# A change to a kernel

A Trainium2 kernel in Tile. Each change is traced through the code before it is run; then its result is given, and at the end why.

## The inputs

From the reference program:

~~~python
D_MODEL = 1024
BATCH = 1
SEQ = 1024
DEPTH = 1
DEC_BATCH = 8
DEC_SEQ = 16
PAST_LEN = 256
CHUNK = 64
Q_BLOCK = 2 * CHUNK
HEAD_DIM = 64
H_R = 8
H_F = 8
W_R = H_R * HEAD_DIM
W_F = H_F * HEAD_DIM
DECAY_LORA = 64
AAA_LORA = 64
GATE_LORA = 128
R_COLS = 3 * W_R + DECAY_LORA + AAA_LORA + GATE_LORA
F_COLS = 3 * W_F + H_F
G_COLS = 2 * D_MODEL
P_TOT = R_COLS + F_COLS + G_COLS
SPLIT_R = [W_R, 2 * W_R, 3 * W_R, 3 * W_R + DECAY_LORA, 3 * W_R + DECAY_LORA + AAA_LORA]
D_FF = -(-8 * D_MODEL // (3 * 256)) * 256
EPS = 1e-6
GN_EPS = 64e-5
SCALE = HEAD_DIM ** -0.5
kernel_name = "rwkv7_fox_gated_streaming_step"
_drawn_inputs = setup_inputs
def setup_inputs(seed: int = 0) -> dict:
    key = jax.random.key(seed)
    ks = iter(jax.random.split(key, 40))
    nrm = lambda shape, scale: jax.random.normal(next(ks), shape, jnp.float32) * scale
    uni = lambda shape, lo, hi: jax.random.uniform(next(ks), shape, jnp.float32, lo, hi)
    return {
        'x_prompt': nrm((BATCH, SEQ, D_MODEL), 1.0),
        'x_sample': nrm((DEC_BATCH, DEC_SEQ, D_MODEL), 1.0),
        'cache_fox_k': nrm((DEPTH, DEC_BATCH, PAST_LEN, H_F, HEAD_DIM), 1.0),
        'cache_fox_v': nrm((DEPTH, DEC_BATCH, PAST_LEN, H_F, HEAD_DIM), 1.0),
        'cache_fox_logf': jax.nn.log_sigmoid(3.0 + nrm((DEPTH, DEC_BATCH, PAST_LEN, H_F), 1.0)),
        'state_rwkv': nrm((DEPTH, DEC_BATCH, H_R, HEAD_DIM, HEAD_DIM), 0.5),
        'state_shift': nrm((DEPTH, DEC_BATCH, 1, R_COLS), 1.0),
        'norm1_g': 1.0 + nrm((DEPTH, D_MODEL), 0.1),
        'w_in': nrm((DEPTH, D_MODEL, P_TOT), D_MODEL ** -0.5),
        'rwkv_mu': uni((DEPTH, R_COLS), 0.0, 1.0),
        'rwkv_w0': uni((DEPTH, W_R), -6.5, -1.5),
        'rwkv_w2': nrm((DEPTH, DECAY_LORA, W_R), 0.1),
        'rwkv_a0': nrm((DEPTH, W_R), 0.1),
        'rwkv_a2': nrm((DEPTH, AAA_LORA, W_R), 0.5 * AAA_LORA ** -0.5),
        'rwkv_g2': nrm((DEPTH, GATE_LORA, W_R), GATE_LORA ** -0.5),
        'rwkv_k_k': 0.85 + nrm((DEPTH, W_R), 0.05),
        'rwkv_k_a': 1.0 + nrm((DEPTH, W_R), 0.05),
        'rwkv_r_k': nrm((DEPTH, H_R, HEAD_DIM), 0.1),
        'rwkv_lnx_g': 1.0 + nrm((DEPTH, W_R), 0.1),
        'rwkv_lnx_b': nrm((DEPTH, W_R), 0.01),
        'fox_bf': 3.0 + nrm((DEPTH, H_F), 0.5),
        'p_a': nrm((DEPTH, W_R, D_MODEL), W_R ** -0.5),
        'p_b': nrm((DEPTH, W_F, D_MODEL), W_F ** -0.5),
        'w_out': nrm((DEPTH, D_MODEL, D_MODEL), D_MODEL ** -0.5),
        'norm2_g': 1.0 + nrm((DEPTH, D_MODEL), 0.1),
        'w_gate': nrm((DEPTH, D_MODEL, D_FF), D_MODEL ** -0.5),
        'w_up': nrm((DEPTH, D_MODEL, D_FF), D_MODEL ** -0.5),
        'w_down': nrm((DEPTH, D_FF, D_MODEL), D_FF ** -0.5),
        'final_g': 1.0 + nrm((D_MODEL,), 0.1),
    }
def setup_inputs(seed=0):
    import zlib
    import numpy as np
    out = dict(_drawn_inputs(seed))
    spreads = {}
    factors = {'cache_fox_logf': 2.822, 'rwkv_lnx_b': 8.0}
    for name, (base, spread) in spreads.items():
        noise = np.random.default_rng([zlib.crc32(name.encode()), seed]).standard_normal(out[name].shape)
        drawn = base * np.exp(spread * noise) if base else spread * noise
        out[name] = __import__('jax').numpy.asarray(drawn.astype(out[name].dtype))
    for name, factor in factors.items():
        out[name] = (out[name] * factor).astype(out[name].dtype)
    return out
~~~

## The kernel

This version passes the check below. Parts that the changes do not touch are left out, as marked.

~~~python
import math
from contextlib import ExitStack
import concourse.bass as bass
import concourse.tile as tile
from concourse import mybir
from concourse._compat import with_exitstack
F32 = mybir.dt.float32
F32R = mybir.dt.float32r
BF16 = mybir.dt.bfloat16
AF = mybir.ActivationFunctionType
ALU = mybir.AluOpType
AX = mybir.AxisListType
PSUM = bass.MemoryType.PSUM
DRAM = bass.MemoryType.DRAM
P = 128
DM = 1024
NK = DM // P
SEQ = 1024
NB = 8
DT = 16
PAST = 256
NT = SEQ + NB * DT
NTT = NT // P
G = 384
NG = NT // G
# ... lines 26 to 29 left out
DFF = 2816
NF = DFF // P
# ... lines 32 to 37 left out
UT = 192
NUN = NT // UT
# ... lines 40 to 44 left out
NLO = 2
# ... lines 46 to 48 left out
def hybrid_kernel(ctx: ExitStack, tc: tile.TileContext, d, o):
    nc = tc.nc
    V, S, T, GP = nc.vector, nc.scalar, nc.tensor, nc.gpsimd
    mult, add, sub = ALU.mult, ALU.add, ALU.subtract
    def dma(out, in_):
        return nc.sync.dma_start(out, in_)
    def dma2(out, in_):
        nc.scalar.dma_start(out, in_)
    def pool(name, bufs=1, space=None, side=None, stack=ctx):
        kw = {}
        if space is not None:
            kw["space"] = space
        if side is not None:
            kw["side"] = side
        return stack.enter_context(tc.tile_pool(name=name, bufs=bufs, reuse_waits="tile", **kw))
    dram = pool("dram", 1, DRAM)
    u_s = dram.tile([RC, NT], F32, name="u_s")
    q_s = dram.tile([WR, NT], F32, name="q_s")
    k_s = dram.tile([WR, NT], F32, name="k_s")
    v_s = dram.tile([NT, WR], F32, name="v_s")
    g_s = dram.tile([2 * DM, NT], F32, name="g_s")
    oa_s = dram.tile([WR, NT], F32, name="oa_s")
# ... lines 71 to 76 stand in the diff
    ident = const.tile([P, P], F32, name="ident")
    GP.memset(ident, 0.0)
    GP.affine_select(out=ident, in_=ident, compare_op=ALU.not_equal, fill=1.0, base=0,
                     pattern=[[-1, P]], channel_multiplier=1)
    epsb = const.tile([P, 1], F32, name="epsb")
    GP.memset(epsb, EPS)
    def row_gain(pl, src, name):
        t_ = pl.tile([P, DM], F32, name=name, bufs=1)
        dma(t_, src.broadcast_to([P, DM]))
        return t_
    def xrow(i):
        if i < 8:
            return d["x_prompt"][0, i * P:(i + 1) * P, :]
        return d["x_sample"].rearrange("b t m -> (b t) m")
    def rstd_of(xt, junk):
        ss = small.tile([P, 1], F32, tag="ss", name="ss")
        S.activation(junk, xt, AF.Square, accum_out=ss)
        rs = small.tile([P, 1], F32, tag="rs", name="rs")
        S.activation(rs, ss, AF.Sqrt, scale=1.0 / DM, bias=epsb)
# ... lines 96 to 98 left out
    def norm_T(xt, hn, gbt, i, hi, lo, psp, pstag):
        rr = rstd_of(xt, hn)
        V.scalar_tensor_tensor(hn, in0=xt, scalar=rr, in1=gbt, op0=mult, op1=mult)
        turned(hn, i, hi, lo, psp, pstag)
    def turned(hn, i, hi, lo, psp, pstag):
        g, j = i // 3, (i % 3) * P
        for q in range(2):
            ps = psp.tile([P, 4, P], F32, tag=pstag, name="psn")
            for kk in range(4):
                k = 4 * q + kk
                T.transpose(ps[:, kk, :], hn[:, k * P:(k + 1) * P], ident)
            hs = hi[g][:, 4 * q:4 * q + 4, j:j + P]
            S.copy(hs, ps)
            V.tensor_tensor(lo[g][:, 4 * q:4 * q + 4, j:j + P], ps, hs.bitcast(F32), op=sub)
    raw_pool = []
    def load_w(wp, src, K, M, name, c0=0, hi=None, lo=None, eng=V):
        raw = (raw_pool or [wp])[0].tile([P, K, M], F32, tag="wraw", name="raw_" + name, bufs=wp_raw)
        dma(raw, src)
        if hi is None:
            hi = wp.tile([P, K, M], F32R, tag="hi", name="hi_" + name)
            lo = wp.tile([P, K, M], F32R, tag="lo", name="lo_" + name)
        S.copy(hi[:, :, c0:c0 + M], raw)
        eng.tensor_tensor(lo[:, :, c0:c0 + M], raw, hi[:, :, c0:c0 + M].bitcast(F32), op=sub)
        return hi, lo
    def mm3(ps, wh, wl, xh, xl, nk, k0=0, k1=None):
        for k in range(k0, nk if k1 is None else k1):
            T.matmul(ps, wh(k), xh(k), start=(k == 0), stop=False)
            T.matmul(ps, wh(k), xl(k), start=False, stop=False)
            r = T.matmul(ps, wl(k), xh(k), start=False, stop=(k == nk - 1))
        return r
    st1 = ExitStack()
    wp_raw = 1
    par = pool("par", 1, side="left", stack=st1)
    sth = ExitStack()
    hp = pool("hp", 1, side="right", stack=sth)
    wp1 = pool("wp1", 2, side="right", stack=sth)
    h_hi = [hp.tile([P, NK, G], F32R, name=f"hh{g}") for g in range(NG)]
    h_lo = [hp.tile([P, NK, G], F32R, name=f"hl{g}") for g in range(NG)]
    psg = pool("psg", 3, PSUM, side="right", stack=sth)
    stg = pool("stg", 2, side="right", stack=sth)
# ... lines 139 to 144 left out
    def parameters(pl):
        prow = pl.tile([46, P], F32, name="prow", bufs=1)
        r0 = 0
        for nm in ("rwkv_mu", "rwkv_w0", "rwkv_a0", "rwkv_k_k", "rwkv_k_a", "rwkv_lnx_g", "rwkv_lnx_b", "rwkv_r_k"):
            a = d[nm]
            a = a[0].rearrange("h e -> (h e)") if len(a.shape) == 3 else a[0]
            n = a.shape[0] // P
            dma(prow[r0:r0 + n, :], a.rearrange("(n p) -> n p", p=P))
            pcol[nm] = r0
            r0 += n
        sh_in = pl.tile([14 * NB, P], F32, name="sh_in", bufs=1)
        dma(sh_in, d["state_shift"][0, :, 0, :].rearrange("b (c p) -> (b c) p", p=P))
        pps = psg.tile([P, 512], F32, tag="gm", name="pps")
        T.transpose(pps[:, :r0], prow[:r0, :], ident[:r0, :r0])
        V.tensor_copy(prm[:, :r0], pps[:, :r0])
        V.tensor_scalar(omu, prm[:, 0:14], -1.0, 1.0, op0=mult, op1=add)
        V.tensor_scalar(oka, prm[:, pcol["rwkv_k_a"]:pcol["rwkv_k_a"] + 4], -1.0, 1.0, op0=mult, op1=add)
        shps = psg.tile([P, 512], F32, tag="gm", name="shps")
        T.transpose(shps[:, :14 * NB], sh_in, ident[:14 * NB, :14 * NB])
        V.tensor_copy(shT.rearrange("p c b -> p b c"), shps[:, :14 * NB].rearrange("p (b c) -> p b c", b=NB))
    def pc(nm, i):
        return prm[:, pcol[nm] + i:pcol[nm] + i + 1]
    pending = []
    emitted = set()
    def need(*items):
        while any(it not in emitted for it in items):
            D(1)
    def flush():
        while pending:
            pending.pop(0)()
    def w_in_tile(c0, M):
        return load_w(wp1, d["w_in"][0, :, c0:c0 + M].rearrange("(k p) m -> p k m", p=P), NK, M, f"c{c0}", eng=GP)
    ahead = []
    def gemm_fm(c0, M, evac, done=None):
        w = []
        cur = []
        ahead.append(lambda: w or w.extend(w_in_tile(c0, M)))
        def piece(g, q):
            if g == 0 and q == 0:
                ahead.pop(0)()
                if ahead and not first:
                    ahead[0]()
            if q == 0:
                cur[:] = [psg.tile([P, 512], F32, tag="gm", name="gm")]
            ps = cur[0]
            hi, lo = w
            newest[:] = [mm3(ps[:M, :G], lambda k: hi[:, k, :], lambda k: lo[:, k, :],
                             lambda k: h_hi[g][:, k, :], lambda k: h_lo[g][:, k, :], NK, q, q + 1)]
# ... lines 193 to 202 left out
        for _ in range(n):
            if fq:
                fq.pop(0)()
    def rwkv_tile(ct):
        mu, om = prm[:, ct:ct + 1], omu[:, ct:ct + 1]
        prev = []
        def evac(g, ps):
# ... lines 210 to 217 left out
            if g < 2:
                prev.append(par.tile([P, 1], F32, tag="cv", name="cv", bufs=4))
# ... lines 220 to 237 left out
    first = []
# ... lines 239 to 241 left out
    with tc.tile_pool(name="ph0", bufs=3, reuse_waits="tile", side="left") as ph0:
        g1B = None
        for i in range(NTT):
# ... lines 245 to 250 left out
            hn = ph0.tile([P, DM], F32, tag="hn", name="hn")
# ... lines 252 to 272 left out
    for h0 in (0, 64):
# ... lines 274 to 327 left out
    def W(us):
# ... lines 329 to 341 left out
    def unit_load(u_):
# ... lines 343 to 349 left out
        for ct in (12, 13):
            t_ = rp.tile([P, UT], F32, tag=f"lo{ct}", name=f"lo{ct}", bufs=NLO)
# ... lines 352 to 354 left out
    def prologue(u_, us, out):
# ... lines 356 to 359 left out
        kk = tt_()
# ... lines 361 to 364 left out
        for z in range(2):
            pw, pa_ = ms(), ms()
            for y in (2 * z, 2 * z + 1):
                cs = slice((y % 2) * UT, (y % 2 + 1) * UT)
                T.matmul(pw[:, cs], lw[0:64, y * P:(y + 1) * P], LT[0:64, :], start=True, stop=True)
                T.matmul(pa_[:, cs], lw[64:128, y * P:(y + 1) * P], LT[64:128, :], start=True, stop=True)
            for y in (2 * z, 2 * z + 1):
                cs = slice((y % 2) * UT, (y % 2 + 1) * UT)
# ... lines 373 to 375 left out
        for gs in HALF:
# ... lines 377 to 379 left out
        S.activation(kk, kk, AF.Exp, scale=-0.5)
        yield
        V.tensor_tensor(kk, kr, kk, op=mult)
# ... lines 383 to 386 left out
        V.tensor_tensor_scan(dd, rmask, sw, 0.0, op0=mult, op1=add)
# ... lines 388 to 394 left out
        V.tensor_tensor(sw, dd, sw, op=sub)
        e3 = tt_()
        S.activation(e3, dd, AF.Exp, scale=KAPPA)
        e1 = sw
        S.activation(e1, sw, AF.Exp, scale=-KAPPA)
        e2 = dd
        S.activation(e2, dd, AF.Exp, scale=-KAPPA)
# ... lines 402 to 412 left out
        for y in range(4):
            gs = slice(y * UT, (y + 1) * UT)
            V.tensor_scalar(k2[:, gs], a[:, gs], pc("rwkv_k_a", y), oka[:, y:y + 1], op0=mult, op1=add)
        V.tensor_tensor(uk, k2, uk, op=mult)
        k2 = uk
        V.tensor_tensor(a, a, e3, op=mult)
        rk = tt_()
        for y in range(4):
            gs = slice(y * UT, (y + 1) * UT)
# ... lines 422 to 424 left out
        for gs in HALF:
# ... lines 426 to 428 left out
        out.update(kk=kk, a=a, k2=k2, e1=e1, e2=e2, e3=e3, bv=bv, dmn=dmn, sc=sc, scs=scs)
    def epilogue(u_, yT, bv, LG):
        sq = tt_()
        for gs in HALF:
# ... lines 433 to 437 left out
        for gs in HALF:
# ... lines 439 to 441 left out
        S.activation(sq, sq, AF.Exp, scale=-0.5)
        V.tensor_tensor(yT, yT, sq, op=mult)
        for y in range(4):
            gs = slice(y * UT, (y + 1) * UT)
            V.tensor_scalar(yT[:, gs], yT[:, gs], pc("rwkv_lnx_g", y), pc("rwkv_lnx_b", y), op0=mult, op1=add)
        V.tensor_tensor(yT, yT, bv, op=add)
        yield
        for z, gs in enumerate(HALF):
# ... lines 450 to 454 left out
    def rwkv_unit(u_, us, nu, pre, last):
# ... lines 456 to 458 left out
        kk, a, k2, e1, e2, e3, bv, dmn, sc, scs = (
            pre[n] for n in ("kk", "a", "k2", "e1", "e2", "e3", "bv", "dmn", "sc", "scs"))
        nxt_pre, nxt, nus = {}, [], None
        def step(g):
            for x in g:
                next(x, None)
# ... lines 465 to 491 left out
        def masked(dst, src, c0, hs, eng=V):
# ... lines 493 to 517 left out
        for q in range(4):
            qs = slice(32 * q, 32 * q + 32)
            t0 = 32 * (q % 2)
# ... lines 521 to 525 left out
        X = inv_tile()
# ... lines 527 to 529 left out
        for s in range(15):
            n, m = 15 - s, s + 1
            tmp = rp.tile([P, P], F32, tag="tmp", name="tmp", bufs=2)
# ... lines 533 to 564 left out
        ps = ms()
# ... lines 566 to 572 left out
        ps, ps1 = ms(), ms()
# ... lines 574 to 586 left out
        for q, qs in enumerate(QS):
            t0 = 32 * (q % 2)
# ... lines 589 to 592 left out
        ps = ms()
# ... lines 594 to 598 left out
        for h0 in (0, 64):
            hi(S.copy, p1[h0 + 32:h0 + 64, :], ps[h0 + 32:h0 + 64, :NC12 * 32])
        W(1.5)
        ps = ms()
# ... lines 603 to 606 left out
        for h0 in (0, 64):
# ... lines 608 to 748 left out
    def forget_tile():
        x = lfp.tile([P, NTT * 8], F32, name="fx")
        e = lfp.tile([P, NTT * 8], F32, name="fe")
        y = lfp.tile([P, NTT * 8], F32, name="fy")
        def evac(g, ps):
# ... lines 754 to 756 left out
            def later():
                pt = psg.tile([P, 512], F32, tag="gm", name="lfps")
# ... lines 759 to 762 left out
        def finish():
# ... lines 764 to 776 left out
    def qkv_tile(kind, ct):
        c0 = FC0 + {"q": 0, "k": WR, "v": 2 * WR}[kind] + ct * P
        def evac(g, ps):
# ... lines 780 to 788 left out
            def later():
                pt = psg.tile([P, 3, P], F32, tag="gm", name="pt")
                for j in range(3):
                    T.transpose(pt[:, j, :], s_[:, j * P:(j + 1) * P], ident)
                t_ = stg.tile([P, 3, P], F32, tag="tg", name="tg")
# ... lines 794 to 823 left out
        for _ in prologue(0, us, pre):
# ... lines 825 to 830 left out
        for _ in last[0]:
# ... lines 832 to 836 left out
    shr = rp.tile([P, P], F32, tag="tmp", name="shr", bufs=2)[0:126, :]
# ... lines 838 to 844 left out
    stf = ExitStack()
    psf = pool("psf", 1, PSUM, side="left", stack=stf)
    with tc.tile_pool(name="cum", bufs=1, reuse_waits="tile", side="left") as fp:
        lr = fp.tile([8, SEQ], F32, name="lr8")
        for x in range(2):
            ps = psf.tile([P, 512], F32, tag="pt", name="lrp", bufs=2)
# ... lines 851 to 856 left out
        V.tensor_tensor_scan(cc, one, lr, 0.0, op0=mult, op1=add)
# ... lines 858 to 861 left out
        V.tensor_tensor(cl, cc, ch, op=sub)
# ... lines 863 to 883 left out
        kr = fx.tile([P, SEQ], F32, tag="raw", name=f"kr{h}", bufs=4)
# ... lines 885 to 890 left out
        qr = fx.tile([P, SEQ], F32, tag="raw", name=f"qr{h}", bufs=4)
# ... lines 892 to 897 left out
        qx = fx.tile([68, SEQ], F32, tag="raw", name=f"qx{h}", bufs=4)
# ... lines 899 to 901 left out
        kx = fx.tile([68, SEQ], F32, tag="raw", name=f"kx{h}", bufs=4)
# ... lines 903 to 910 left out
    def prompt_scores(i, ka, kb, qa, qb):
# ... lines 912 to 914 left out
        pt_ = fx.tile([P, 512 * nb], F32, tag=f"pp{nb}", name="pp", bufs=5)
        nm = fx.tile([P, nb], F32, tag=f"nm{nb}", name="nm", bufs=3)
        parts = []
        for b in range(nb):
            k0, k1 = b * 512, min(n, (b + 1) * 512)
# ... lines 920 to 935 left out
        for b, (ps, k0, k1, w) in enumerate(parts):
# ... lines 937 to 946 left out
    def prompt_pv(h, g, pts, vv, fill):
        ops = psf.tile([P, 512], F32, tag="o", name="ops", bufs=1)
# ... lines 949 to 951 left out
            ps = psf.tile([P, 512], F32, tag="pt", name="ptp", bufs=2)
# ... lines 953 to 973 left out
    def sample_constants():
# ... lines 975 to 977 left out
        for hf in range(2):
            dma(lfc[:, :, hf, :], d["cache_fox_logf"][0].rearrange("b (x p) h -> p b x h", p=P)[:, :, hf, :])
        for nm, src in (("c", lfc), ("n", lf[:, 8, :])):
            fh = fsc.tile(list(src.shape), F32R, name="lfh" + nm)
            fl = fsc.tile(list(src.shape), F32R, name="lfl" + nm)
            V.tensor_copy(fh, src)
            V.tensor_tensor(fl, src, fh.bitcast(F32), op=sub)
            lfq.append((fh, fl))
        GP.memset(qblk, 0.0)
        for c in range(4):
            for y in range(2):
                hs = slice(64 * y, 64 * y + 64)
                GP.tensor_copy(qblk[hs, c, :, y * DT:(y + 1) * DT], qn[hs, c, :].rearrange("p (b t) -> p b t", t=DT))
        tmp = fsc.tile([P, 512], F32, name="trt")
        GP.memset(tmp, 1.0)
        GP.memset(tmp[:, 384:512], 0.0)
        GP.affine_select(out=tmp[:, 256:384], in_=tmp[:, 256:384], compare_op=ALU.is_gt, fill=0.0, base=0,
                         pattern=[[-1, P]], channel_multiplier=1)
        GP.tensor_copy(trb, tmp)
# ... lines 997 to 1001 left out
        GP.memset(tmp[0:DT, :], 0.0)
        GP.affine_select(out=tmp[0:DT, 0:240], in_=tmp[0:DT, 0:240], compare_op=ALU.is_ge, fill=NEG, base=-112,
                         pattern=[[1, 240]], channel_multiplier=0)
        GP.affine_select(out=tmp[0:DT, 0:240], in_=tmp[0:DT, 0:240], compare_op=ALU.is_ge, fill=NEG, base=112,
                         pattern=[[-1, 240]], channel_multiplier=1)
        GP.tensor_copy(band, tmp[0:DT, 0:240])
        GP.tensor_copy(sel, ident[:DT, :DT].unsqueeze(1).broadcast_to([DT, 8, DT]))
    def branch_a(ct):
        w, cur = [], []
        def piece(g, q):
            cs = slice(ct * P, (ct + 1) * P)
            if g == 0 and q == 0:
                raw = pa.tile([P, 4, P], F32, tag="raw", name="raw_a", bufs=3)
                dma(raw, d["p_a"][0, :, cs].rearrange("(k p) m -> p k m", p=P))
                hi = pa.tile([P, 4, P], F32R, tag="hi", name="hi_a", bufs=3)
                lo = pa.tile([P, 4, P], F32R, tag="lo", name="lo_a", bufs=3)
                S.copy(hi, raw)
                GP.tensor_tensor(lo, raw, hi.bitcast(F32), op=sub)
                w[:] = [hi, lo]
            hi, lo = w
            oh, ol = oa[g]
            gsl = g_s[cs, g * G:(g + 1) * G]
            if q == 0:
                t_ = pa.tile([P, G], F32, tag="gt", name="ga", bufs=4)
                dma(t_, gsl)
                ps = psm.tile([P, 512], F32, tag="p", name="pm", bufs=3 - n_x)
                cur[:] = [t_, ps]
            t_, ps = cur
            newest[:] = [mm3(ps[:, :G], lambda k: hi[:, k, :], lambda k: lo[:, k, :],
# ... lines 1031 to 1033 left out
            V.tensor_tensor(t_, t_, ps[:, :G], op=mult)
            dma2(gsl, t_)
        return [lambda g=g, q=q: piece(g, q) for g in range(NG) for q in range(2)]
# ... lines 1037 to 1041 left out
    sta, stm = ExitStack(), ExitStack()
    nxt = head_load(0)
    for h in range(8):
        hd = nxt
        for g in range(2):
            pts = [prompt_scores(4 * g + j, *hd[:4]) for j in range(4)]
            prompt_pv(h, g, pts, *hd[4:], ())
            if g == 0 and h < 7:
                with tc.issue_after(turns[-2].ins) if h else ExitStack():
                    nxt = head_load(h + 1)
# ... lines 1052 to 1057 left out
        if h == raw_h:
            raw_pool.append(fx)
            wp_raw = 2
        if h == fox_h - 1:
            D(len(fq))
            flush()
            sth.close()
            fsc = pool("fsc", 1, side="right", stack=stm)
            psm = pool("psm", 1, PSUM, side="right", stack=stm)
            psx.append(pool("psx", 1, PSUM, side="right", stack=sta))
# ... lines 1068 to 1077 left out
            pa = pool("pa", 1, side="right", stack=sta)
            for x in range(NG):
                raw = pa.tile([P, 4, G], F32, tag="oraw", name="oraw", bufs=1)
                dma(raw, oa_s.rearrange("(k p) t -> p k t", p=P)[:, :, x * G:(x + 1) * G])
                hi = pa.tile([P, 4, G], F32R, name=f"oah{x}")
                lo = pa.tile([P, 4, G], F32R, name=f"oal{x}")
                S.copy(hi, raw)
                GP.tensor_tensor(lo, raw, hi.bitcast(F32), op=sub)
                oa.append((hi, lo))
            for ct in range(8):
                fq += branch_a(ct)
        if h == fox_h:
            sample_constants()
    D(len(fq))
    stx.close()
    sta.close()
# ... lines 1094 to 1101 stand in the diff
        return act.tile([P, NK, G], F32R, tag="act", name=name)
    def branch_b(g):
        w = G if g < 2 else SEQ - 2 * G
        raw = mo.tile([P, 4, G], F32, tag="oraw", name="oraw", bufs=1)
        GP.dma_start(raw[:, :, 0:w], ob_s.rearrange("(k p) t -> p k t", p=P)[:, :, g * G:g * G + w])
        hi = mo.tile([P, 4, G], F32R, tag="oh", name=f"obh{g}", bufs=2)
        lo = mo.tile([P, 4, G], F32R, tag="ol", name=f"obl{g}", bufs=2)
        S.copy(hi[:, :, 0:w], raw[:, :, 0:w])
        V.tensor_tensor(lo[:, :, 0:w], raw[:, :, 0:w], hi[:, :, 0:w].bitcast(F32), op=sub)
        if g == 2:
            S.copy(hi[:, :, w:], oT)
            V.tensor_tensor(lo[:, :, w:], oT, hi[:, :, w:].bitcast(F32), op=sub)
        m_hi[g], m_lo[g] = act_tile(f"mh{g}"), act_tile(f"ml{g}")
        ob[g] = (hi, lo)
    ob = {}
    m_hi, m_lo = [None] * NG, [None] * NG
    loads = []
    def merge(g):
        w, cur = [], []
        def piece(ct, q):
            if ct == 0 and q == 0:
                branch_b(g)
            if ct % 2 == 0 and q == 0:
                hi = wp2.tile([P, 4, 2 * P], F32R, tag="hi", name="hi_p")
                lo = wp2.tile([P, 4, 2 * P], F32R, tag="lo", name="lo_p")
                raw = wp2.tile([P, 4, 2 * P], F32, tag="wraw", name="raw_p", bufs=wp_raw)
                loads[:] = [dma(raw, d["p_b"][0, :, ct * P:(ct + 2) * P].rearrange("(k p) m -> p k m", p=P))]
                S.copy(hi, raw)
                GP.tensor_tensor(lo, raw, hi.bitcast(F32), op=sub)
                w[:] = [hi, lo]
            hi, lo = w
            cs = slice((ct % 2) * P, (ct % 2 + 1) * P)
            oh, ol = ob[g]
            if q == 0:
                gb = mo.tile([P, G], F32, tag="gt", name="gb", bufs=3)
                dma(gb, g_s[DM + ct * P:DM + (ct + 1) * P, g * G:(g + 1) * G])
                ta = mo.tile([P, G], F32, tag="ta", name="ta", bufs=3)
                dma(ta, g_s[ct * P:(ct + 1) * P, g * G:(g + 1) * G])
                ps = psm.tile([P, 512], F32, tag="p", name="pm", bufs=3 - n_x)
                cur[:] = [gb, ta, ps]
            gb, ta, ps = cur
            mm3(ps[:, :G], lambda k: hi[:, k, cs], lambda k: lo[:, k, cs],
# ... lines 1144 to 1147 left out
            V.tensor_tensor(gb, gb, ta, op=add)
            S.copy(m_hi[g][:, ct, :], gb)
            V.tensor_tensor(m_lo[g][:, ct, :], gb, m_hi[g][:, ct, :].bitcast(F32), op=sub)
        return [lambda ct=ct, q=q: piece(ct, q) for ct in range(8) for q in range(2)]
    def stream(b):
        kc = fs.tile([P, 2, WR], F32, tag="kc", name="kc", bufs=2)
        vc = fs.tile([P, 2, WR], F32, tag="vc", name="vc", bufs=2)
        with tc.issue_after(loads[0].ins) if loads and b > 1 else ExitStack():
            dma(kc, d["cache_fox_k"][0, b].rearrange("(x p) h e -> p x (h e)", p=P))
            dma(vc, d["cache_fox_v"][0, b].rearrange("(x p) h e -> p x (h e)", p=P))
        kcT = fs.tile([P, 4, 256], F32, tag="kcT", name="kcT", bufs=2)
        for c2 in range(2):
            ps = psf.tile([P, 512], F32, tag="pt", name="kps", bufs=2)
            for c in range(2):
                for x in range(2):
                    T.transpose(ps[:, (2 * c + x) * P:(2 * c + x + 1) * P],
                                kc[:, x, (2 * c2 + c) * P:(2 * c2 + c + 1) * P], ident)
            S.copy(kcT[:, 2 * c2:2 * c2 + 2, :], ps.rearrange("p (c t) -> p c t", c=2))
# ... lines 1166 to 1180 left out
        nm = fs.tile([P, 1], F32, tag="nms", name="nms", bufs=2)
        V.tensor_reduce(nm, sp[:, 0:384], axis=AX.X, op=ALU.max, negate=True)
        pr = fs.tile([P, 384], F32, tag="prs", name="prs", bufs=2)
        sm = fs.tile([P, 1], F32, tag="sms", name="sms", bufs=2)
        S.activation(pr, sp[:, 0:384], AF.Exp, bias=nm, accum_out=sm)
        rc = fs.tile([P, 1], F32, tag="rcs", name="rcs", bufs=2)
        V.reciprocal(rc, sm)
        V.tensor_scalar(pr, pr, rc, None, op0=mult)
        pp = psf.tile([P, 512], F32, tag="pt", name="ppt", bufs=2)
        for x in range(3):
            T.transpose(pp[:, x * P:(x + 1) * P], pr[:, x * P:(x + 1) * P], ident)
        pT = fs.tile([P, 3, P], F32, tag="pT", name="pT", bufs=2)
        V.tensor_copy(pT.rearrange("p x t -> p (x t)"), pp[:, 0:384])
        ops = psf.tile([P, 512], F32, tag="o", name="opss", bufs=1)
        for c in range(4):
            for y in range(2):
                h = 2 * c + y
                for x in range(3):
                    vv = vc[:, x, :] if x < 2 else vn
                    T.matmul(ops[64 * y:64 * y + 64, c * DT:(c + 1) * DT], vv[:, h * 64:(h + 1) * 64],
                             pT[:, x, h * DT:(h + 1) * DT], start=(x == 0), stop=(x == 2))
        S.copy(oT[:, :, b * DT:(b + 1) * DT], ops[:, 0:64].rearrange("p (c t) -> p c t", t=DT))
    for g in range(2):
        fq += merge(g)
    for b in range(NB):
        stream(b)
        D(smp_d[b])
    D(len(fq))
    stf.close()
# ... lines 1210 to 1229 stand in the diff
            S.activation(hn[:, 3 * Q:], x1[i][:, 3 * Q:], AF.Square, accum_out=ss)
            rs = small.tile([P, 1], F32, tag="rs", name="rs")
            S.activation(rs, ss, AF.Sqrt, scale=1.0 / DM, bias=part2[:, i:i + 1])
            rr = small.tile([P, 1], F32, tag="rr", name="rr")
            V.reciprocal(rr, rs)
# ... lines 1235 to 1241 stand in the diff
            for s in range(2):
                c0 = q * Q + s * P
                load_w(wp2, d["w_out"][0, :, c0:c0 + P].rearrange("(k p) m -> p k m", p=P), NK, P, "o",
                       c0=s * P, hi=hi, lo=lo)
            for i in range(NTT):
                g, j = i // 3, (i % 3) * P
                xt = wo.tile([P, Q], F32, tag="xq", name="xq", bufs=3)
                dma(xt, xrow(i)[:, q * Q:(q + 1) * Q])
                ps = pso.tile([P, 512], F32, tag="po", name="po", bufs=3)
                for k in range(NK):
                    mh, ml = m_hi[g][:, k, j:j + P], m_lo[g][:, k, j:j + P]
                    T.matmul(ps[:, :Q], mh, hi[:, k, :], start=(k == 0), stop=False)
                    T.matmul(ps[:, :Q], mh, lo[:, k, :], start=False, stop=False)
                    T.matmul(ps[:, :Q], ml, hi[:, k, :], start=False, stop=(k == NK - 1))
                V.tensor_tensor(x1[i][:, q * Q:(q + 1) * Q], ps[:, :Q], xt, op=add)
                if q == 2:
# ... lines 1258 to 1304 stand in the diff
        part, late = [None, None], []
        def finish(i, hf, xs, r):
# ... lines 1307 to 1315 stand in the diff
                GP.tensor_tensor(yo[:, cs], xs, gB[:, cs], op=mult)
            if hf == 0:
                V.tensor_scalar(bb, ss, 1.0 / DM, EPS, op0=mult, op1=add)
                return
            if late:
                with tc.issue_after(r.ins):
                    late.pop(0)()
            def scaled():
                rs = small.tile([P, 1], F32, tag="rs", name="rs")
                S.activation(rs, ss, AF.Sqrt, scale=1.0 / DM, bias=bb)
                rr = small.tile([P, 1], F32, tag="rr", name="rr")
                V.reciprocal(rr, rs)
                if i < 8:
                    V.tensor_scalar(yo, yo, rr, None, op0=mult)
                    dma(o["y_p"][0, i * P:(i + 1) * P, :], yo)
                    return
                ys = o["y_s"].rearrange("b t m -> (b t) m")
                S.activation(yo[:, 0:512], yo[:, 0:512], AF.Copy, scale=rr)
                V.scalar_tensor_tensor(yo[:, 512:], in0=xs, scalar=rr, in1=gB[:, 512:], op0=mult, op1=mult)
                dma2(ys[:, 0:512], yo[:, 0:512])
                dma(ys[:, 512:], yo[:, 512:])
# ... lines 1337 to 1349 stand in the diff
        "w_gate", "w_up", "w_down", "final_g"]
_OUTS = [("y_p", (1, 1024, 1024)), ("y_s", (8, 16, 1024)),
         ("k_p", (1, 1, 1024, 8, 64)), ("v_p", (1, 1, 1024, 8, 64)), ("lf_p", (1, 1, 1024, 8)),
         ("state_p", (1, 1, 8, 64, 64)), ("shift_p", (1, 1, 1, 1792)),
         ("k_s", (1, 8, 16, 8, 64)), ("v_s", (1, 8, 16, 8, 64)), ("lf_s", (1, 8, 16, 8)),
         ("state_s", (1, 8, 8, 64, 64)), ("shift_s", (1, 8, 1, 1792))]
def kernel(**inputs):
    import numpy as _np
    import concourse.bacc as _bacc
    import concourse.tile as _tile
    from concourse.bass_utils import run_bass_kernel_spmd as _run
    nc = _bacc.Bacc("TRN2", target_bir_lowering=False, num_devices=1)
# ... lines 1362 to 1371 left out
    return tuple(r.results[0][f"out_{name}"] for name, _ in _OUTS)
~~~

## The check

Each version is built for the chip and then run in the instruction-level simulator with its race detector on. The run must end, and the outputs must be finite and agree with the reference within bounds. A version can fail by a data race, a semaphore race, a deadlock, NaN or inf, wrong values, a read of memory that it has not written, or a refusal by the build. The simulator fills memory that was never written with NaN and refuses most reads of bytes that still belong to an earlier tile. Tile gives a tile its slot at its first write; tiles of one tag take their slots in the order in which the code first writes them, while other ready work may be reordered; a deadlock over slots is found when the kernel is built.

## Change 1, to the kernel above

~~~diff
--- before.py
+++ after.py
@@ -71,6 +71,9 @@
     ob_s = dram.tile([WR, NT], F32, name="ob_s")
     qa_s = dram.tile([8, 4, SEQ], F32, name="qa_s")
     ka_s = dram.tile([8, 4, SEQ], F32, name="ka_s")
+    x1_s = dram.tile([NT, DM], F32, name="x1_s")
+    h2_s = dram.tile([DM, NT], F32, name="h2_s")
+    a_s = dram.tile([DFF, NT], F32, name="a_s")
     const = pool("const", 1, side="left")
     small = pool("small", 4, side="left")
     lfp = pool("lfp", 1, side="left")
@@ -1094,8 +1097,9 @@
     st1.close()
     raw_pool.clear()
     wp_raw = 3
-    wp2 = pool("wp2", 3, side="left")
-    act = pool("act", 6, side="left")
+    stw = ExitStack()
+    wp2 = pool("wp2", 3, side="left", stack=stw)
+    act = pool("act", 6, side="left", stack=stw)
     fs = pool("fs", 1, side="right", stack=stm)
     mo = pool("mo", 1, side="right", stack=stm)
     def act_tile(name):
@@ -1210,20 +1214,15 @@
     fq += merge(2)
     D(len(fq))
     stm.close()
-    x1p = pool("x1p", 1, side="left")
+    x1p = pool("x1p", 1, side="left", stack=stw)
     x1 = [x1p.tile([P, DM], F32, name=f"x1_{i}") for i in range(NTT)]
     with tc.tile_pool(name="wo", bufs=2, reuse_waits="tile", side="right") as wo, \
             tc.tile_pool(name="pso", bufs=2, reuse_waits="tile", space=PSUM, side="left") as pso:
         Q = 256
         lag2 = 2
         gB = row_gain(wo, d["norm2_g"], "gB")
-        f_hi, f_lo = [None] * NG, [None] * NG
         part2 = wo.tile([P, NTT], F32, name="part2", bufs=1)
         def norm2(i):
-            g = i // 3
-            if i % 3 == 0:
-                f_hi[g] = act.tile([P, NK, G], F32R, tag="act", name=f"fh{g}")
-                f_lo[g] = act.tile([P, NK, G], F32R, tag="act", name=f"fl{g}")
             hn = wo.tile([P, DM], F32, tag="hn", name="hn2", bufs=3)
             GP.tensor_tensor(hn[:, 0:3 * Q], x1[i][:, 0:3 * Q], gB[:, 0:3 * Q], op=mult)
             ss = small.tile([P, 1], F32, tag="ss", name="ss")
@@ -1235,7 +1234,16 @@
             V.tensor_scalar(hn[:, 0:2 * Q], hn[:, 0:2 * Q], rr, None, op0=mult)
             S.activation(hn[:, 2 * Q:3 * Q], hn[:, 2 * Q:3 * Q], AF.Copy, scale=rr)
             V.scalar_tensor_tensor(hn[:, 3 * Q:], in0=x1[i][:, 3 * Q:], scalar=rr, in1=gB[:, 3 * Q:], op0=mult, op1=mult)
-            turned(hn, i, f_hi, f_lo, pso, "pt")
+            hT = wo.tile([P, NK, P], F32, tag="hT", name="hT", bufs=2)
+            for q in range(2):
+                ps = pso.tile([P, 4, P], F32, tag="pt", name="psn")
+                for kk in range(4):
+                    T.transpose(ps[:, kk, :], hn[:, (4 * q + kk) * P:(4 * q + kk + 1) * P], ident)
+                if q == 0:
+                    S.copy(hT[:, 0:4, :], ps)
+                else:
+                    V.tensor_copy(hT[:, 4:8, :], ps)
+            dma2(h2_s.rearrange("(k p) t -> p k t", p=P)[:, :, i * P:(i + 1) * P], hT)
         for q in range(4):
             hi = wo.tile([P, NK, Q], F32R, tag="hi", name="hi_o")
             lo = wo.tile([P, NK, Q], F32R, tag="lo", name="lo_o")
@@ -1258,47 +1266,204 @@
                     hn = wo.tile([P, DM], F32, tag="hn", name="hn2", bufs=3)
                     S.activation(hn[:, 0:3 * Q], x1[i][:, 0:3 * Q], AF.Square, accum_out=part2[:, i:i + 1])
                     V.tensor_scalar(part2[:, i:i + 1], part2[:, i:i + 1], 1.0 / DM, EPS, op0=mult, op1=add)
-                if q == 3 and i >= lag2:
-                    norm2(i - lag2)
+                if q == 3:
+                    dma2(x1_s[i * P:(i + 1) * P, :], x1[i])
+                    if i >= lag2:
+                        norm2(i - lag2)
         for i in range(NTT - lag2, NTT):
             norm2(i)
-    with tc.tile_pool(name="ff", bufs=4, reuse_waits="tile", side="right") as ff, \
-            tc.tile_pool(name="psu", bufs=2, reuse_waits="tile", space=PSUM, side="right") as psu:
-        gB = ff.tile([P, DM], F32, name="gF", bufs=1)
+    stw.close()
+    CT = ((0, 256), (512, 320))
+    OPS = ("b11", "t2", "b21", "t3", "t1", "t4", "b22")
+    KH = NK // 2
+    stf = ExitStack()
+    wr = pool("wr", 1, side="left", stack=stf)
+    ring = 14
+    def w_op(name):
+        return (wr.tile([P, KH, P], F32R, tag="w", name=name + "h", bufs=ring),
+                wr.tile([P, KH, P], F32R, tag="w", name=name + "l", bufs=ring))
+    def split(hl, src):
+        S.copy(hl[0], src)
+        V.tensor_tensor(hl[1], src, hl[0].bitcast(F32), op=sub)
+        return hl
+    def w_ops(nm, f):
+        raws = [wr.tile([P, KH, 2 * P], F32, tag="raw", name="raw_" + nm, bufs=3) for _ in range(2)]
+        for x in range(2):
+            dma(raws[x], d[nm][0, x * 512:(x + 1) * 512, f * P:(f + 2) * P].rearrange("(k p) m -> p k m", p=P))
+        a11, a21 = raws[0][:, :, 0:P], raws[0][:, :, P:2 * P]
+        a12, a22 = raws[1][:, :, 0:P], raws[1][:, :, P:2 * P]
+        w = {}
+        w["a11"] = split(w_op("a11"), a11)
+        def rest(order):
+            for n in order:
+                if n == "s1":
+                    V.tensor_tensor(a22, a21, a22, op=add)
+                    w[n] = split(w_op(n), a22)
+                elif n == "s3":
+                    V.tensor_tensor(a21, a11, a21, op=sub)
+                    w[n] = split(w_op(n), a21)
+                elif n == "s2":
+                    V.tensor_tensor(a11, a22, a11, op=sub)
+                    w[n] = split(w_op(n), a11)
+                elif n == "s4":
+                    V.tensor_tensor(a12, a12, a11, op=sub)
+                    w[n] = split(w_op(n), a12)
+                else:
+                    w[n] = split(w_op(n), dict(a12=a12, a22=a22)[n])
+        return w, rest
+    xo = pool("xo", 1, side="left", stack=stf)
+    X = {}
+    for n in OPS:
+        X[n] = [[xo.tile([P, KH, w], F32R, name=f"{n}{z}{c}") for c, (t0, w) in enumerate(CT)] for z in ("h", "l")]
+    tp = pool("tp", 1, side="right", stack=stf)
+    psa = pool("psa", 1, PSUM, side="right", stack=stf)
+    def x_ops(c):
+        t0, w = CT[c]
+        hv = h2_s.rearrange("(k p) t -> p k t", p=P)
+        b = {}
+        for n in ("b11", "b21", "b12", "b22"):
+            b[n] = tp.tile([P, KH, 320], F32, tag="b", name=n, bufs=4)
+            k0, h0 = KH * (n[1] == "2"), t0 + w * (n[2] == "2")
+            dma(b[n][:, :, 0:w], hv[:, k0:k0 + KH, h0:h0 + w])
+        v = {n: t_[:, :, 0:w] for n, t_ in b.items()}
+        def put(n, src):
+            split((X[n][0][c], X[n][1][c]), src)
+        put("b11", v["b11"])
+        yield
+        put("b21", v["b21"])
+        yield
+        V.tensor_tensor(v["b11"], v["b12"], v["b11"], op=sub)
+        put("t1", v["b11"])
+        put("b22", v["b22"])
+        yield
+        V.tensor_tensor(v["b12"], v["b22"], v["b12"], op=sub)
+        V.tensor_tensor(v["b22"], v["b22"], v["b11"], op=sub)
+        put("t2", v["b22"])
+        yield
+        put("t3", v["b12"])
+        yield
+        V.tensor_tensor(v["b21"], v["b21"], v["b22"], op=sub)
+        put("t4", v["b21"])
+    def prod(ps, a, b, c, first):
+        (ah, al), (bh, bl) = a, (X[b][0][c], X[b][1][c])
+        for k in range(KH):
+            T.matmul(ps, ah[:, k, :], bh[:, k, :], start=(first and k == 0), stop=False)
+            T.matmul(ps, ah[:, k, :], bl[:, k, :], start=False, stop=False)
+            T.matmul(ps, al[:, k, :], bh[:, k, :], start=False, stop=(k == KH - 1))
+    SEQ7 = (("a11", "b11"), ("s2", "t2"), ("a12", "b21"), ("s3", "t3"), ("s1", "t1"), ("a22", "t4"), ("s4", "b22"))
+    acts = {}
+    class Seven:
+        def __init__(self, nm, f, c):
+            self.nm, self.f, self.c, self.w = nm, f, c, CT[c][1]
+            self.ps = [None] * 3
+            self.t = {}
+        def bank(self, x):
+            if self.ps[x] is None:
+                self.ps[x] = psa.tile([P, 512], F32, tag=f"{'ABC'[x]}{self.c}", name=f"m{'ABC'[x]}")
+            return self.ps[x][:, :self.w]
+        def tmp(self, n):
+            t_ = tp.tile([P, 320], F32, tag="c", name=n, bufs=6)
+            self.t[n] = t_[:, :self.w]
+            return self.t[n]
+        def out(self, i, j, psum=None, a=None, b=None):
+            key = (self.f + i, self.c)
+            w = self.w
+            if self.nm == "w_gate":
+                if j == 0 and key not in acts:
+                    acts[key] = tp.tile([P, 640], F32, tag="g", name="act", bufs=4)
+                g = acts[key][:, j * w:(j + 1) * w]
+                if psum is not None:
+                    S.activation(g, psum, AF.Silu)
+                else:
+                    V.tensor_tensor(g, a, b, op=add)
+                    S.activation(g, g, AF.Silu)
+                return
+            g = acts[key][:, j * w:(j + 1) * w]
+            if psum is not None:
+                V.tensor_tensor(g, g, psum, op=mult)
+            else:
+                t_ = self.tmp("y")
+                V.tensor_tensor(t_, a, b, op=add)
+                V.tensor_tensor(g, g, t_, op=mult)
+        def leave(self, i):
+            if self.nm == "w_up":
+                t0, w = CT[self.c]
+                f = self.f + i
+                dma2(a_s[f * P:(f + 1) * P, t0:t0 + 2 * w], acts.pop((f, self.c))[:, 0:2 * w])
+        def step(self, n, W):
+            a, b = SEQ7[n]
+            x = (0, 1, 0, 1, 2, 1, 2)[n]
+            ps = self.bank(x)
+            prod(ps, W[a], b, self.c, n in (0, 1, 4))
+            if n == 0:
+                S.copy(self.tmp("m1"), ps)
+            elif n == 1:
+                V.tensor_tensor(self.tmp("u2"), self.t["m1"], ps, op=add)
+            elif n == 2:
+                self.out(0, 0, psum=ps)
+            elif n == 3:
+                V.tensor_tensor(self.tmp("u3"), self.t["m1"], ps, op=add)
+            elif n == 4:
+                if (self.f + 1, self.c) not in acts:
+                    acts[(self.f + 1, self.c)] = tp.tile([P, 640], F32, tag="g", name="act", bufs=4)
+                self.out(1, 1, a=self.t["u3"], b=ps)
+            elif n == 5:
+                self.out(1, 0, a=self.t["m1"], b=ps)
+                self.leave(1)
+            else:
+                self.out(0, 1, a=self.t["u2"], b=ps)
+                self.leave(0)
+    WORD = ("s1", "s3", "s2", "a12", "a22", "s4")
+    for f in range(0, NF, 2):
+        for nm in ("w_gate", "w_up"):
+            w, rest = w_ops(nm, f)
+            sv = [Seven(nm, f, c) for c in range(2)]
+            if f == 0 and nm == "w_gate":
+                gens = [x_ops(0), x_ops(1)]
+                for c in range(2):
+                    for _ in gens[c]:
+                        pass
+                    if c == 0:
+                        rest(WORD)
+                    for n in range(7):
+                        sv[c].step(n, w)
+                continue
+            rest(WORD)
+            for n in range(7):
+                for c in range(2):
+                    sv[c].step(n, w)
+    stf.close()
+    with tc.tile_pool(name="fd", bufs=1, reuse_waits="tile", side="left") as fd, \
+            tc.tile_pool(name="psd", bufs=4, reuse_waits="tile", space=PSUM, side="left") as psd, \
+            tc.tile_pool(name="fy", bufs=1, reuse_waits="tile", side="right") as fy:
+        nbw = 7
+        x1 = [fy.tile([P, DM], F32, name=f"x1_{i}") for i in range(NTT)]
+        gB = fy.tile([P, DM], F32, name="gF")
         dma(gB, d["final_g"].unsqueeze(0).broadcast_to([P, DM]))
-        def gate_up(f):
-            ah = ff.tile([P, NT], F32R, tag="ah", name="ah")
-            al = ff.tile([P, NT], F32R, tag="al", name="al")
-            cs = slice(f * P, (f + 1) * P)
-            ws = [load_w(wp2, d[n][0, :, cs].rearrange("(k p) m -> p k m", p=P), NK, P, n) for n in ("w_gate", "w_up")]
-            for g in range(NG):
-                gs = slice(g * G, (g + 1) * G)
-                pp = []
-                for x, (hi, lo) in enumerate(ws):
-                    ps = psu.tile([P, 512], F32, tag=f"gu{x}", name=f"gu{x}")
-                    mm3(ps[:, :G], lambda k: hi[:, k, :], lambda k: lo[:, k, :],
-                        lambda k: f_hi[g][:, k, :], lambda k: f_lo[g][:, k, :], NK)
-                    pp.append(ps)
-                sl = ff.tile([P, G], F32, tag="sl", name="sl", bufs=2)
-                S.activation(sl, pp[0][:, :G], AF.Silu)
-                V.tensor_tensor(sl, sl, pp[1][:, :G], op=mult)
-                S.copy(ah[:, gs], sl)
-                V.tensor_tensor(al[:, gs], sl, ah[:, gs].bitcast(F32), op=sub)
-            return ah, al
-        def down(fs_, acts, done=None):
-            ws = [load_w(wp2, d["w_down"][0, f * P:(f + 1) * P, :].rearrange("p (k m) -> p k m", m=P), NK, P, "d") for f in fs_]
+        def down_ops(f):
+            raw = fd.tile([P, DM], F32, tag="wraw", name="raw_d", bufs=2)
+            dma(raw, d["w_down"][0, f * P:(f + 1) * P, :])
+            ar = fd.tile([P, NT], F32, tag="araw", name="raw_act", bufs=2)
+            dma(ar, a_s[f * P:(f + 1) * P, :])
+            wh = fd.tile([P, DM], F32R, tag="wh", name="hi_d", bufs=nbw)
+            wl = fd.tile([P, DM], F32R, tag="wl", name="lo_d", bufs=nbw)
+            ah = fd.tile([P, NT], F32R, tag="ah", name="ah", bufs=nbw)
+            al = fd.tile([P, NT], F32R, tag="al", name="al", bufs=nbw)
+            split((wh, wl), raw)
+            split((ah, al), ar)
+            return wh, wl, ah, al
+        def down(ops, done=None):
+            n = len(ops)
             for i in range(NTT):
+                ts_ = slice(i * P, (i + 1) * P)
                 for hf in range(2):
-                    ps = psu.tile([P, 512], F32, tag="dn", name="dn", bufs=3)
-                    n = len(fs_)
-                    for x in range(n):
-                        ah, al = acts[x][0][:, i * P:(i + 1) * P], acts[x][1][:, i * P:(i + 1) * P]
-                        wh = ws[x][0].rearrange("p k m -> p (k m)")[:, hf * 512:(hf + 1) * 512]
-                        wl = ws[x][1].rearrange("p k m -> p (k m)")[:, hf * 512:(hf + 1) * 512]
-                        T.matmul(ps, ah, wh, start=(x == 0), stop=False)
-                        T.matmul(ps, ah, wl, start=False, stop=False)
-                        T.matmul(ps, al, wh, start=False, stop=(x == n - 1))
-                    xs = x1[i][:, hf * 512:(hf + 1) * 512]
+                    cs = slice(hf * 512, (hf + 1) * 512)
+                    ps = psd.tile([P, 512], F32, tag="dn", name="dn")
+                    for x, (wh, wl, ah, al) in enumerate(ops):
+                        T.matmul(ps, ah[:, ts_], wh[:, cs], start=(x == 0), stop=False)
+                        T.matmul(ps, ah[:, ts_], wl[:, cs], start=False, stop=False)
+                        T.matmul(ps, al[:, ts_], wh[:, cs], start=False, stop=(x == n - 1))
+                    xs = x1[i][:, cs]
                     r = V.tensor_tensor(xs, xs, ps, op=add)
                     if done is not None:
                         done(i, hf, xs, r)
@@ -1307,9 +1472,9 @@
             cs = slice(hf * 512, (hf + 1) * 512)
             if hf == 0:
                 part[0] = small.tile([P, 1], F32, tag="bb", name="bb")
-                part[1] = ff.tile([P, DM], F32, tag="yo", name="yo", bufs=3)
+                part[1] = fy.tile([P, DM], F32, tag="yo", name="yo", bufs=3)
             bb, yo = part
-            jk = ff.tile([P, 512], F32, tag="jk", name="jk", bufs=1)
+            jk = fy.tile([P, 512], F32, tag="jk", name="jk", bufs=1)
             ss = small.tile([P, 1], F32, tag="ss", name="ss")
             S.activation(jk, xs, AF.Square, accum_out=ss)
             if i < 8 or hf == 0:
@@ -1337,13 +1502,17 @@
             late.append(scaled)
             if i == 8:
                 late.pop(0)()
-        prev = None
-        for f in range(0, NF, 2):
-            cur = ([f, f + 1], [gate_up(f), gate_up(f + 1)])
-            if prev is not None:
-                down(*prev)
-            prev = cur
-        down(*prev, finish)
+        groups, f = [], 0
+        for n in (2, 4, 4, 4, 4, 4):
+            groups.append(range(f, f + n))
+            f += n
+        cur = [down_ops(f) for f in groups[0]]
+        for i in range(NTT):
+            dma(x1[i], x1_s[i * P:(i + 1) * P, :])
+        for x in range(len(groups)):
+            nxt = [down_ops(f) for f in groups[x + 1]] if x + 1 < len(groups) else None
+            down(cur, finish if nxt is None else None)
+            cur = nxt
 _INS = ["x_prompt", "x_sample", "cache_fox_k", "cache_fox_v", "cache_fox_logf", "state_rwkv", "state_shift",
         "norm1_g", "w_in", "rwkv_mu", "rwkv_w0", "rwkv_w2", "rwkv_a0", "rwkv_a2", "rwkv_g2", "rwkv_k_k",
         "rwkv_k_a", "rwkv_r_k", "rwkv_lnx_g", "rwkv_lnx_b", "fox_bf", "p_a", "p_b", "w_out", "norm2_g",
~~~

### Trace

1. The hunks, in order.
- DRAM tiles `x1_s`, `h2_s`, `a_s` are added.
- `wp2`, `act` and `x1p` move onto the stack `stw`.
- `norm2` turns into `hT` and stores to `h2_s`; `x1[i]` is stored to `x1_s`.
- `stw.close()` is followed by pools `wr`, `xo`, `tp`, `psa`. The gate and up products become a seven-product scheme: tags "w" (14 slots), "raw" (3), "b" (4), "c" (6), "g" (4), PSUM tags A, B, C per column part.
- The results go to `a_s`.
- A new down phase has pools `fd`, `psd`, `fy`, `nbw = 7`, and reloads `x1`.
- `finish` takes `yo` and `jk` from `fy`.
- The driver loop uses groups 2,4,4,4,4,4.

2. Who writes the DRAM tiles before they are read? `h2_s`: i=0 writes columns 0:128, i=4 writes 512:640, i=8 writes 1024:1152, over all 8 k blocks, so 1024 by 1152 is covered. `x1_s`: rows i*128 are stored at q == 3, after the last quarter of `x1[i]` is added. `a_s`: `leave` writes 2*256 columns at 0 and 2*320 at 512, so 0:512 and 512:1152, for f and f+1. Reads follow in code order and Tile tracks the tiles. Closed.

3. `norm2`: "pt" in `pso` is one bank, [128, 4, 128] fp32. `S.copy` and `V.tensor_copy` fill blocks 0:4 and 4:8 of `hT` before the store. Both engines may read PSUM. Closed.

4. Space of the product phase, per partition. `wr`: 14*2048 + 3*4096 = 40960. `xo`: 7*2*(4096 + 5120) = 129024. `tp`: 4*5120 + 6*1280 + 4*2560 = 38400. The sum is 208384, against about 212992 usable (208 KiB), which leaves 4608. `ident` takes 512, `small` about 512 with 32-byte slots, and `lfp` about 1200 visible. No overflow is shown. `psa` has six tags of one bank, six of eight. `fd` is 8192 + 9216 + 57344 + 64512 = 139264 and `fy` 55296; this fits.

5. The algebra of the activation side. `t1` = b12-b11. `b22` is put before it is overwritten. `v["b12"]` becomes b22-b12 = t3, `v["b22"]` becomes b22-t1 = t2, and `t4` = b21-t2, the negated Winograd operand, which is added. Bank A gathers a11*b11 and a12*b21; bank B gathers s2*t2, s3*t3, a22*t4; bank C gathers s1*t1 and s4*b22. With `m1`, `u2` and `u3` the four outputs have the right form, if the operands are right.
The flags: start is set only for n in 0, 1, 4 with k == 0, each the first matmul of its own bank. Later products add, since the bits stay set. The Trainium skill's PSUM page allows a synchronised read of a partial sum mid-group. Closed.

6. The weight side, in the order `WORD = ("s1", "s3", "s2", "a12", "a22", "s4")`. "s1" does `V.tensor_tensor(a22, a21, a22, op=add)`, so the raw block a22 now holds a21+a22. "s3" makes a21 = a11-a21. "s2" makes a11 = s1-a11, which is right. "a12" splits the original.
Does "a22" still find the original? It splits `dict(a12=a12, a22=a22)["a22"]`, the same view, overwritten by "s1" and never restored. `W["a22"]` is therefore s1. The product with t4 uses a21+a22, and output (1,0) is off by a21*t4, a full-size term, for every odd f tile and half the tokens. If the run got that far, its values would be wrong.

7. Ring "w": one call writes 14 tiles and the ring has 14. The next call's tiles wait only for earlier matmuls, which need nothing from the next call. "raw": two tiles per call over three slots, released by splits already issued. "b": four, and part 1 waits for the splits of part 0. "g": gate opens (f, c) and (f+1, c) for both c, four tiles; up pops them. The next gate's tiles wait for their stores. Closed.

8. Tag "c", six slots, taken by `tmp`. For `w_gate`, `out` with a and b writes straight into `g`, so only m1, u2, u3 take slots. The first gate runs part by part, three at a time. A later gate runs both parts together: m1, m1, u2, u2, u3, u3, exactly six. It fits.

9. Now `w_up` at f = 0. The `continue` applies only to `w_gate`, so the loop is n outer and c inner.
- n=0: m1 of c0 and c1, slots 1 and 2.
- n=1: u2, u2, slots 3 and 4.
- n=2: the psum path, with no tmp.
- n=3: u3, u3, slots 5 and 6.
- n=4, c0: `t_ = self.tmp("y")`, then `V.tensor_tensor(t_, a, b, op=add)` with a = u3. That is a seventh tile.

Which of the six is free by then? m1 is last read at n=5, in `self.out(1, 0, a=self.t["m1"], b=ps)`. u2 is last read at n=6. u3 of c1 is last read at n=4, c1. u3 of c0 is read by this very instruction. Each of those last reads is itself the first write of a y tile.

10. Can reordering free a slot? First writes of one tag keep code order, so this y must come after all six and before every later y. The remaining reader of each held tile is a y write: the first needs a slot freed by itself or by a later one. The instruction that reads u3 cannot finish before its own output has a slot. The cycle closes whatever the engines do. Leftover gate tiles only add to the demand, though they drain.

11. The down phase: `nbw = 7`, with a current group of 4 and a next of 4. The eighth needs a release by `down(cur)`, whose matmuls do not read the next group; its evacuations are ready work that may go ahead. Unlike step 9, there is no data cycle. `x1` in `fy` is loaded before the adds.

12. Two faults stand. The a22 overwrite would give wrong finite values on every schedule, but only in a run. The slot cycle in tag "c" at the first `w_up`, n=4, is independent of schedule and is found when the kernel is built, hence met first. The forecast is a deadlock over slots.

Verdict before the run: it deadlocks (chance of passing: 2 in 100).

### Result

The version deadlocked.

~~~text
DeadlockException: Deadlock detected!
Tile y_14793 (needed by I-14794, InstTensorTensor from kernel.py::1386) is waiting for a slot of tag 'c' of pool 'tp' (bufs=6); all of that tag's slots are held by m1_14679, m1_14694, u2_14709, u2_14724, u3_14764, u3_14778.
Tile mB_14942 (needed by I-14943, InstMatmult from kernel.py::1350) is waiting for a slot of tag 'B0' of pool 'psa' (bufs=1); all of that tag's slots are held by mB_14696.
Tile mB_14957 (needed by I-14958, InstMatmult from kernel.py::1350) is waiting for a slot of tag 'B1' of pool 'psa' (bufs=1); all of that tag's slots are held by mB_14711.
Tile mC_15028 (needed by I-15029, InstMatmult from kernel.py::1350) is waiting for a slot of tag 'C0' of pool 'psa' (bufs=1); all of that tag's slots are held by mC_14780.
Tile mC_15044 (needed by I-15045, InstMatmult from kernel.py::1350) is waiting for a slot of tag 'C1' of pool 'psa' (bufs=1); all of that tag's slots are held by mC_14796.
Tile a11h_15120 (needed by I-15122, InstTensorCopy from kernel.py::1286) is waiting for a slot of tag 'w' of pool 'wr' (bufs=14); all of that tag's slots are held by a12h_14899, a12l_14900, a22h_14903, a22l_14904, s1h_14885, s1l_14886, s2h_14895, s2l_14896, s3h_14890, s3l_14891, s4h_14662, s4h_14908, s4l_14663, s4l_14909.
Tile raw_w_gate_15363 (needed by I-15365, InstDMACopy from kernel.py::54) is waiting for a slot of tag 'raw' of pool 'wr' (bufs=3); all of that tag's slots are held by raw_w_gate_15362, raw_w_up_15116, raw_w_up_15117.
If the tiles on a line above must be live at the same time, raise bufs= for their tag or give some of them another tag.
  line 1538, in kernel: with _tile.TileContext(nc) as tc:
~~~

## Trying a fix

Step 9 found it: y_14793 is the seventh "c" tile, while two each of m1, u2 and u3 hold all six slots. Summing in place in `a`, on its last read, removes y. Step 6's overwritten `a22` also needs mending: split it before "s1".

~~~diff
--- before.py
+++ after.py
@@ -1383,7 +1383,6 @@
                 V.tensor_tensor(g, g, psum, op=mult)
             else:
-                t_ = self.tmp("y")
-                V.tensor_tensor(t_, a, b, op=add)
-                V.tensor_tensor(g, g, t_, op=mult)
+                V.tensor_tensor(a, a, b, op=add)
+                V.tensor_tensor(g, g, a, op=mult)
         def leave(self, i):
             if self.nm == "w_up":
@@ -1414,5 +1413,5 @@
                 self.out(0, 1, a=self.t["u2"], b=ps)
                 self.leave(0)
-    WORD = ("s1", "s3", "s2", "a12", "a22", "s4")
+    WORD = ("a22", "s1", "s3", "s2", "a12", "s4")
     for f in range(0, NF, 2):
         for nm in ("w_gate", "w_up"):
~~~

Each `w_up` call now takes exactly six "c" slots, and u3, m1 and u2 are last read where they are overwritten, at n = 4, 5 and 6. No space is added. Splitting `a22` first keeps the original block for t4, while "s1", "s3" and "s2" keep their mutual order; the ring "w" still serves 14 tiles. The remaining risks are the numerical margin of the seven-product form and the down phase, which this run never reached. A pass is likely. Chance of passing: 84 in 100.

The patched version stopped with an error in the simulator.

~~~text
RuntimeError: I-14430: start=False matmul into mA_14400 outside an open accumulation group in that PSUM bank (none started, already stopped, or the data belongs to another group): missing start=True?
~~~

### A second try, on top of the first

The slot cycle is gone; a fault that it hid now shows. The message names `mA_14400`, a bank A tile. `prod` ends every product with `stop=(k == KH - 1)`, so a11 times b11 at n=0 closes its group. Bank A's next product is n=2, for which `n in (0, 1, 4)` is false: its first matmul has start=False after the stop. Banks B (n=3, n=5) and C (n=6) repeat the slip. Step 5 closed the flags on written bits alone. One repair is a complete group per product. Since `m1`, `u2`, `u3` and output (1,1) read the sums halfway, complete groups avoid relying on such reads; the carried sums then move to SBUF: `u3` from `u2`, `u2` plus s1 times t1, output (1,0) from `u3`.

~~~diff
--- before.py
+++ after.py
@@ -1345,8 +1345,8 @@
         V.tensor_tensor(v["b21"], v["b21"], v["b22"], op=sub)
         put("t4", v["b21"])
-    def prod(ps, a, b, c, first):
+    def prod(ps, a, b, c):
         (ah, al), (bh, bl) = a, (X[b][0][c], X[b][1][c])
         for k in range(KH):
-            T.matmul(ps, ah[:, k, :], bh[:, k, :], start=(first and k == 0), stop=False)
+            T.matmul(ps, ah[:, k, :], bh[:, k, :], start=(k == 0), stop=False)
             T.matmul(ps, ah[:, k, :], bl[:, k, :], start=False, stop=False)
             T.matmul(ps, al[:, k, :], bh[:, k, :], start=False, stop=(k == KH - 1))
@@ -1394,5 +1394,5 @@
             x = (0, 1, 0, 1, 2, 1, 2)[n]
             ps = self.bank(x)
-            prod(ps, W[a], b, self.c, n in (0, 1, 4))
+            prod(ps, W[a], b, self.c)
             if n == 0:
                 S.copy(self.tmp("m1"), ps)
@@ -1400,13 +1400,15 @@
                 V.tensor_tensor(self.tmp("u2"), self.t["m1"], ps, op=add)
             elif n == 2:
-                self.out(0, 0, psum=ps)
+                self.out(0, 0, a=self.t["m1"], b=ps)
             elif n == 3:
-                V.tensor_tensor(self.tmp("u3"), self.t["m1"], ps, op=add)
+                V.tensor_tensor(self.tmp("u3"), self.t["u2"], ps, op=add)
             elif n == 4:
                 if (self.f + 1, self.c) not in acts:
                     acts[(self.f + 1, self.c)] = tp.tile([P, 640], F32, tag="g", name="act", bufs=4)
-                self.out(1, 1, a=self.t["u3"], b=ps)
+                S.copy(self.tmp("y"), ps)
+                V.tensor_tensor(self.t["u2"], self.t["u2"], ps, op=add)
+                self.out(1, 1, a=self.t["y"], b=self.t["u3"])
             elif n == 5:
-                self.out(1, 0, a=self.t["m1"], b=ps)
+                self.out(1, 0, a=self.t["u3"], b=ps)
                 self.leave(1)
             else:
~~~

Every product now opens and closes its own group, and each bank is read before its next start. The four outputs keep their sums: m1 ends at n=2, u3 at n=5, u2 at n=6. The returning y brings tag "c" to eight tiles a call, but both m1 slots are released at n=2, before y at n=4, so six suffice without a cycle. Remaining risks are the numerical margin and the down phase, whose values no run has shown. Chance of passing: 85 in 100.

The patched version passed the check.

The pass bears out both tries: the slot cycle and the accumulation error are gone, and values agree (not run on a chip). The patch cures the slot fault, and the group fault for the check. It gives up gathering several products in one bank; the seven-product form stays. `out` keeps a `psum is not None` branch that nothing calls now. The early split of `a22` was tested only together with the other edits. The first try's list of remaining risks left out the accumulation groups, which stopped its run.

## Why change 1 failed

Two rules decide the case. By the check's text, a tile takes its slot at its first write, and first writes of one tag keep code order; a new tile of a full tag therefore needs a held tile whose remaining uses wait neither for the new tile's own first write nor for a later first write of that tag. Such uses may stand later in the code, as those in `down(cur)` do for the tags of `fd`. By the second message, a matmul with start=False here needs a group still open in its bank, and a stop=True over the same partitions closes it.

On the chip, the Trainium skill's PSUM page gives the stop flag no observable effect, and the written bits would have let the later products add. The second refusal is therefore the simulator's rule, not a hazard shown on the chip.

Before the change, `gate_up` ran all of `mm3` as one group and read the bank only afterwards, and it multiplied in place in `sl`, so the product took no tile beside its operands.

On a chip. The build stops while the instructions are being ordered, so no program exists and nothing reaches a chip.

The trace in hindsight. Steps 9 and 10 decided the first run, and they hold. Step 5 is wrong for the check: it closed the flags on the written bits, but every `prod` stops its group, so the first matmul of n = 2 was refused, and by the same rule those of n = 3, 5 and 6 would be. Step 12's count of two faults thus misses one.

Step 6's overwrite stands in the code, though no run isolated it; the patched version splits "a22" before "s1" and its values agree. The pass also bears out steps 4 and 11 as to space and `nbw = 7`, since the patch touches neither the pools nor the down phase.

To carry over. When several temporaries share one tag, count those live together on every branch, the `w_up` path as well as the `w_gate` path, and check whether the uses that would free a slot themselves wait for the first write of the tile that needs it, or of a later tile of that tag. When products share a PSUM bank, check the stop flag as well as the start flag.
